# A change to a kernel

A Trainium2 kernel in raw Bass. Each change is traced through the code before it is run; then its result is given, and at the end why.

## The inputs

From the reference program:

~~~python
D_MODEL = 1024
BATCH = 1
SEQ = 256
DEPTH = 2
N_A_LAYERS = DEPTH // 2
N_B_LAYERS = DEPTH - N_A_LAYERS
RMS_EPS = 1e-6
RWKV_HEAD = 64
RWKV_HEADS = D_MODEL // RWKV_HEAD
LORA_DECAY = 64
LORA_AAA = 64
LORA_MV = 32
LORA_GATE = 160
LNX_EPS = 64e-5
ATT_HEAD = 64
HEADS_PER_GROUP = D_MODEL // ATT_HEAD
DILATED_GROUPS = ((128, 1), (512, 4), (2048, 16))
N_GROUPS = len(DILATED_GROUPS)
BLOCK = 128
ROPE_THETA = 10000.0
Q_WIDTH = N_GROUPS * HEADS_PER_GROUP * ATT_HEAD
O_WIDTH = HEADS_PER_GROUP * ATT_HEAD
D_FF = -(-8 * D_MODEL // (3 * 256)) * 256
kernel_name = "yoco_rwkv7_dilated_window_hybrid"
_drawn_inputs = setup_inputs
def setup_inputs(seed: int = 0) -> dict:
    key = jax.random.key(seed)
    ks = iter(jax.random.split(key, 64))
    D, NA, NB = D_MODEL, N_A_LAYERS, N_B_LAYERS
    nrm = lambda shape, scale: jax.random.normal(next(ks), shape, jnp.float32) * scale
    gain = lambda shape: 1.0 + nrm(shape, 0.02)
    return {
        "x": nrm((BATCH, SEQ, D), 1.0),
        "a_norm_g": gain((NA, D)),
        "a_mu": jax.random.uniform(next(ks), (NA, 6, D), jnp.float32),
        "a_w_r": nrm((NA, D, D), D ** -0.5),
        "a_w_k": nrm((NA, D, D), D ** -0.5),
        "a_w_v": nrm((NA, D, D), D ** -0.5),
        "a_w0": jax.random.uniform(next(ks), (NA, D), jnp.float32, -6.5, -1.5),
        "a_w1": nrm((NA, D, LORA_DECAY), D ** -0.5),
        "a_w2": nrm((NA, LORA_DECAY, D), 0.1 * LORA_DECAY ** -0.5),
        "a_a0": nrm((NA, D), 0.1),
        "a_a1": nrm((NA, D, LORA_AAA), D ** -0.5),
        "a_a2": nrm((NA, LORA_AAA, D), 0.5 * LORA_AAA ** -0.5),
        "a_v0": nrm((NA - 1, D), 0.1),
        "a_v1": nrm((NA - 1, D, LORA_MV), D ** -0.5),
        "a_v2": nrm((NA - 1, LORA_MV, D), 0.5 * LORA_MV ** -0.5),
        "a_g1": nrm((NA, D, LORA_GATE), D ** -0.5),
        "a_g2": nrm((NA, LORA_GATE, D), LORA_GATE ** -0.5),
        "a_k_k": 0.85 + nrm((NA, D), 0.05),
        "a_k_a": 1.0 + nrm((NA, D), 0.05),
        "a_r_k": -0.04 + nrm((NA, RWKV_HEADS, RWKV_HEAD), 0.02),
        "a_lnx_g": gain((NA, D)),
        "a_lnx_b": nrm((NA, D), 0.01),
        "a_w_o": nrm((NA, D, D), D ** -0.5),
        "kv_norm_g": gain((D,)),
        "w_kv": nrm((D, 2 * Q_WIDTH), D ** -0.5),
        "k_norm_g": gain((N_GROUPS, ATT_HEAD)),
        "b_norm_g": gain((NB, D)),
        "b_w_q": nrm((NB, D, Q_WIDTH), D ** -0.5),
        "b_q_norm_g": gain((NB, N_GROUPS, ATT_HEAD)),
        "b_w_o": nrm((NB, O_WIDTH, D), O_WIDTH ** -0.5),
        "f_norm_g": gain((DEPTH, D)),
        "f_w_gu": nrm((DEPTH, D, 2 * D_FF), D ** -0.5),
        "f_w_down": nrm((DEPTH, D_FF, D), D_FF ** -0.5),
    }
def setup_inputs(seed=0):
    import zlib
    import numpy as np
    out = dict(_drawn_inputs(seed))
    spreads = {}
    factors = {'a_w1': 8.0,
     'a_w2': 8.0,
     'a_lnx_g': 5.291,
     'a_lnx_b': 8.0,
     'kv_norm_g': 8.0,
     'k_norm_g': 8.0,
     'b_norm_g': 8.0,
     'b_q_norm_g': 8.0,
     'f_norm_g': 2.877}
    for name, (base, spread) in spreads.items():
        noise = np.random.default_rng([zlib.crc32(name.encode()), seed]).standard_normal(out[name].shape)
        drawn = base * np.exp(spread * noise) if base else spread * noise
        out[name] = __import__('jax').numpy.asarray(drawn.astype(out[name].dtype))
    for name, factor in factors.items():
        out[name] = (out[name] * factor).astype(out[name].dtype)
    return out
~~~

## The kernel

This version passes the check below. Parts that the changes do not touch are left out, as marked.

~~~python
import math
import numpy as np
import concourse.bass as bass
from concourse import mybir
from contextlib import ExitStack
F32 = mybir.dt.float32
I32 = mybir.dt.int32
F32R = mybir.dt.float32r
ALU = mybir.AluOpType
ACT = mybir.ActivationFunctionType
AX = mybir.AxisListType
P = 128
D, T = 1024, 256
KT, RT = D // P, T // P
HD = 64
LW, LG = 64, 160
FF = -(-8 * D // (3 * 256)) * 256
NF = FF // P
GROUPS = ((128, 1), (512, 4), (2048, 16))
NG = len(GROUPS)
KAPPA = math.exp(-0.5)
RMS_EPS, LNX_EPS = 1e-6, 64e-5
LEVELS = 7
NEG = -1e30
SCALE = HD ** -0.5
ROWS = ["mu0", "mu1", "mu2", "mu3", "mu4", "mu5", "w0", "a0", "k_k", "k_a", "r_k", "lnx_g", "lnx_b"]
NR = len(ROWS)
# ... lines 28 to 57 left out
CONSTS = constants()
CAT = {}
# ... lines 60 to 63 left out
NCONST = _at
def program(nc, ins, out):
    ctx = ExitStack()
    with ctx:
        def sb(name, shape, dt=F32):
            return ctx.enter_context(nc.sbuf_tensor(name, shape, dt))
        def sem(name):
            return ctx.enter_context(nc.semaphore(name))
# ... lines 72 to 83 left out
        WORK = 28000
# ... lines 85 to 91 left out
        work = first.enter_context(nc.sbuf_tensor("work", [P, WORK], F32))
        def C(name):
            a, n = CAT[name]
            return cst[:, a:a + n]
        ident, halves = C("ident"), C("halves")
        class Carve:
            def __init__(self, at=0):
                self.at = at
            def take(self, size, pattern=None, **k):
                v = work[:, self.at:self.at + size]
                self.at += size
                assert self.at <= WORK, self.at
                return v.rearrange(pattern, **k) if pattern else v
        bank = [ctx.enter_context(nc.psum_tensor(f"bank{i}", [P, 512], F32)) for i in range(3)]
        wide = ctx.enter_context(nc.psum_tensor("wide", [P, 1024], F32))
        bank += [wide[:, 0:512], wide[:, 512:1024]]
        wide2 = ctx.enter_context(nc.psum_tensor("wide2", [P, 1024], F32))
        bank += [wide2[:, 0:512], wide2[:, 512:1024]]
        bank += [ctx.enter_context(nc.psum_tensor("bank7", [P, 512], F32))]
        bank = [b[:, :] for b in bank]
        names = {}
        def S(name):
            if name not in names:
                names[name] = sem(name)
            return names[name]
# ... lines 117 to 119 left out
        M = work[:, 0:8 * 512].rearrange("p (u m t) -> p u m t", u=8, m=4)
# ... lines 121 to 130 left out
        cg = Carve(gat)
        Us = cg.take(8 * P, "p (u t) -> p u t", u=8)
        Uc = cg.take(8 * HD, "p (u t) -> p u t", u=8)
        Tc = cg.take(8 * HD, "p (u t) -> p u t", u=8)
        over_X = cg.take(8 * P)
        Xc = over_X[:, 0:8 * HD].rearrange("p (u t) -> p u t", u=8)
        ar = cg.take(8 * P, "p (n c m t) -> p n c m t", n=2, c=2, m=2)
        sz = cg.take(512, "p (n t) -> p n t", n=2)
        sa = cg.take(512, "p (n t) -> p n t", n=2)
        Gs = cg.take(4 * 129, "p (q t) -> p q t", q=4)
        Gc = cg.take(4 * 129, "p (q t) -> p q t", q=4)
        E1 = cg.take(4 * 129, "p (q t) -> p q t", q=4)
        En = sz.rearrange("p n t -> p (n t)")
        kkr = over_X[:, 0:512].rearrange("p (n t) -> p n t", n=2)
        sq = cg.take(512, "p (n t) -> p n t", n=2)
        nrm = cg.take(512)
        rn = over_X[:, 512:1024]
        kn = cg.take(512)
        t1 = cg.take(512, "p (n t) -> p n t", n=2)
        kT_ = cg.take(512, "p (n t) -> p n t", n=2)
        rkr = cg.take(512, "p (n t) -> p n t", n=2)
        bb = sq.rearrange("p n t -> p (n t)")
        kP = cg.take(512, "p (n t) -> p n t", n=2)
        bP = cg.take(512, "p (n t) -> p n t", n=2)
        vT = cg.take(512)
        gT = cg.take(512)
        bv = nrm
        Vn = cg.take(512, "p (c n i) -> p c n i", c=2, n=2)
        kPn = cg.take(256, "p (n i) -> p n i", n=2)
        bPn = cg.take(256, "p (n i) -> p n i", n=2)
        Zs = cg.take(256)
        UUs = cg.take(512, "p (c n i) -> p c n i", c=2, n=2)
        St = cg.take(256, "p (n i) -> p n i", n=2)
        oc = kkr.rearrange("p n t -> p (n t)")
        osq = kn
        on = cg.take(512, "p (c n i) -> p c n i", c=2, n=2)
        yT = cg.take(512, "p (n t) -> p n t", n=2)
        scratch0 = work[:, WORK - D:WORK]
        levels = C("levels").rearrange("p (l t) -> p l t", l=LEVELS - 1)
        BLK = (slice(0, HD), slice(HD, P))
        NGRP = D // 256
        WO_BANKS = (0, 1, 2, 7)
        EARLY = 3
        first.close()
        second = ExitStack()
        def sb2(name, shape, dt=F32):
            return second.enter_context(nc.sbuf_tensor(name, shape, dt))
        wsp = sb2("wsp", [P, 2, 2, 3072], F32R)
        hsp = sb2("hsp", [P, 2, KT * T], F32R)
        asp = sb2("asp", [P, 2, 2, T], F32R)
        fhn = sb2("fhn", [P, RT, D])
        sg = sb2("sg", [P, 2, T])
        am = sb2("am", [P, T])
        squared = sb2("squared", [P, D])
        PASSES = ((0, 0), (0, 1), (1, 0))
        gus = [wsp[:, b, :, 0:2048].rearrange("p s (k m n) -> p s k m n", k=KT, m=2) for b in range(2)]
        dns = [wsp[:, b, :, 2048:3072] for b in range(2)]
        raw = [ring[:, b * 3072:(b + 1) * 3072] for b in range(2)]
        hparts = hsp[:, :, :].rearrange("p s (k t) -> p s k t", k=KT)
        second.close()
        def sbv(name, shape):
            h = sb(name, shape)
            return h[tuple(slice(0, n) for n in shape)]
        hkq = ctx.enter_context(nc.sbuf_tensor("hkq", [P, 2, 2, KT * T], F32R))
        kparts, qparts = (hkq[:, w, :, :].rearrange("p s (k t) -> p s k t", k=KT) for w in range(2))
        rot = sbv("rot", [P, 2, 2, RT, NG, HD])
        qkg = sbv("qkg", [P, 2, NG, HD])
        asq = sbv("asq", [P, 384])
        akn, am1, am2 = (sbv(n, [P, NG, 2, HD]) for n in ("akn", "am1", "am2"))
        used = 2 * 2 * KT * T + 8 * RT // 2 * NG * HD + 2 * NG * HD + 384 + 3 * NG * 2 * HD
        sb("to_hsp", [P, 2 * 2 * 3072 - used])
        oT = sbv("oT", [P, KT, T])
        once = sbv("once", [P, 4608])
        ahn, ahn2 = (once[:, w * RT * D:(w + 1) * RT * D].rearrange("p (r d) -> p r d", r=RT) for w in range(2))
        akr = once[:, 0:1536].rearrange("p (j n) -> p j n", j=4)
        pr1, pT1 = (once[:, 1536 * (i + 1):1536 * (i + 2)].rearrange("p (h n) -> p h n", h=2) for i in range(2))
        pr0 = rows[:, 0:768].rearrange("p (h n) -> p h n", h=2)
        turned_qk = sbv("turned_qk", [P, 2 * NG * T])
        kTt, qTt = (turned_qk[:, w * NG * T:(w + 1) * NG * T].rearrange("p (g t) -> p g t", g=NG) for w in range(2))
        Vs = sbv("Vs", [P, RT, 384])
        HALF = KT // 2 * NG * P
        UNITS, RAWS = 6, 3
        wpj = ctx.enter_context(nc.sbuf_tensor("wpj", [P, 2, 2, HALF], F32R))
        pT0 = sbv("pT0", [P, 2, 384])
        pr, pT = (pr0, pr1), (pT0, pT1)
        SCORES = ((bank[2][:, 0:384], bank[7][:, 0:384]), (wide[:, 0:768], wide2[:, 0:768]))
        OUT = (bank[2][:, 384:512], bank[7][:, 384:512])
        QK = ((bank[7], bank[2]), (bank[3], bank[5]))
        rawh = [ring[:, i * HALF:(i + 1) * HALF] for i in range(RAWS)]
        asm = gsm
        MS, MV, RS = ([asm[:, a:a + 6] for a in at] for at in ((16, 40), (24, 52), (32, 58)))
        wo_v = wmix[:, :, :].rearrange("p a (b n) -> p (a b) n", n=D)
        s_ident, s_const, s_rows, s_lora = S("ident_loaded"), S("const_loaded"), S("rows_loaded"), S("lora_loaded")
        s_x = [S(f"x{r}_loaded") for r in range(RT)]
        s_gain = [S("gain0_loaded"), S("gain1_loaded")]
        s_wm = [S(f"wmix{i}_loaded") for i in range(4)]
        s_l2 = S("lora2_loaded")
        s_gu = [S(f"gate_up{i}_loaded") for i in range(2)]
        s_dn = [S(f"down{i}_loaded") for i in range(2)]
        s_raw = [S(f"projection_weights{i}_loaded") for i in range(RAWS)]
        s_wo, s_qkg, s_out = S("wo_loaded"), S("qk_gains_loaded"), S("stored")
        block = ctx.enter_context(nc.Block())
        @block.sync
        def _(sp):
            for r in range(RT):
                sp.dma_start(x[:, r, :], ins["x"][0][r * P:(r + 1) * P, :]).then_inc(s_x[r], 16)
            def load_gain(i, src):
                sp.dma_start(gain[:, i, :], src.partition_broadcast(P)).then_inc(s_gain[i], 16)
            sp.dma_start(ident, ins["const"][:, 0:P]).then_inc(s_ident, 16)
            load_gain(0, ins["a_norm_g"][0])
            sp.dma_start(rows[0:NR, :], ins["rows"]).then_inc(s_rows, 16)
            for dst, n in ((w1s, "a_w1"), (a1s, "a_a1"), (g1s, "a_g1")):
                sp.dma_start(dst, ins[n][0].rearrange("(k p) n -> p k n", p=P)).then_inc(s_lora, 16)
            cols = [ins[n][0].rearrange("(k p) n -> p k n", p=P) for n in ("a_w_r", "a_w_k", "a_w_v")]
            wo_rows = ins["a_w_o"][0].rearrange("(g n p) d -> g p n d", p=P, n=2)
            def load_mix(it):
                for i, free in ((1, "pe_k"), (0, "pe_r"), (2, "pe_v")):
                    if it is not None:
                        sp.wait_ge(S(free), it)
                    c0 = 0 if it is None else it * 256
                    sp.dma_start(wmix[:, i, :].rearrange("p (k n) -> p k n", k=KT),
                                 cols[i][:, :, bass.ds(c0, 256)]).then_inc(s_wm[i], 16)
                    if it is None and i == 1:
                        sp.dma_start(cst[:, P:NCONST], ins["const"][:, P:NCONST]).then_inc(s_const, 16)
                if it is not None:
                    sp.wait_ge(S("pe_z"), it * 2)
                    sp.wait_ge(S("pe_g"), it)
                c0 = 0 if it is None else it * 256
                sp.dma_start(w2s[:, :], ins["a_w2"][0][:, bass.ds(c0, 256)]).then_inc(s_l2, 16)
                sp.dma_start(a2s[:, :], ins["a_a2"][0][:, bass.ds(c0, 256)]).then_inc(s_l2, 16)
                sp.dma_start(g2s[:, 0, :], ins["a_g2"][0][0:P, bass.ds(c0, 256)]).then_inc(s_l2, 16)
                sp.dma_start(g2s[0:LG - P, 1, :], ins["a_g2"][0][P:LG, bass.ds(c0, 256)]).then_inc(s_l2, 16)
                if it is not None:
                    sp.wait_ge(S("pe_wo"), it * 4)
                sp.dma_start(wmix[:, 3, :].rearrange("p (n d) -> p n d", n=2),
                             wo_rows[0 if it is None else it]).then_inc(s_wm[3], 16)
            load_mix(None)
            load_gain(1, ins["f_norm_g"][0])
            for it in range(1, NGRP):
                load_mix(it)
            def load_ffn(layer, f, b, n, first):
                gu = ins["f_w_gu"][layer].rearrange("(k p) (m n) -> p m k n", p=P, m=2)
                if not first:
                    sp.wait_ge(S("dve_gu_lo"), n)
                for m in range(2):
                    sp.dma_start(raw[b][:, 0:2048].rearrange("p (k m n) -> p k m n", k=KT, m=2)[:, :, m, :],
                                 gu[:, m, :, bass.ds(f * P, P)]).then_inc(s_gu[b], 16)
                if not first:
                    sp.wait_ge(S("dve_dn_lo"), n)
                sp.dma_start(raw[b][:, 2048:3072], ins["f_w_down"][layer][bass.ds(f * P, P), :]).then_inc(s_dn[b], 16)
            def ffn(layer):
                base = layer * NF
                for b in range(2):
                    load_ffn(layer, b, b, None, True)
                with sp.Fori(1, NF // 2) as i:
                    for b in range(2):
                        done = i * 2 + (base + b - 1)
                        load_ffn(layer, i * 2 + b, b, done, False)
            ffn(0)
            sp.wait_ge(S("dve_hn"), 2 * RT)
            load_gain(0, ins["kv_norm_g"])
            load_gain(1, ins["b_norm_g"][0])
            kvw = ins["w_kv"].rearrange("(k p) (m g n) -> p m k g n", p=P, m=2, g=NG)
            qw = ins["b_w_q"][0].rearrange("(k p) (g n) -> p k g n", p=P, g=NG)
            srcs = [kvw[:, 0], qw, kvw[:, 1]]
            def load_half(p, u, fresh):
                if not fresh:
                    sp.wait_ge(S("dve_w_lo"), p * UNITS + (u + 1 - RAWS))
                c0 = p * P
                k0 = u % 2 * (KT // 2)
                for g in range(NG):
                    sp.dma_start(rawh[u % RAWS].rearrange("p (k g n) -> p k g n", g=NG, n=P)[:, :, g, :],
                                 srcs[u // 2][:, k0:k0 + KT // 2, g, bass.ds(c0, P)]).then_inc(s_raw[u % RAWS], 16)
            sp.wait_ge(S("dve_gu_lo"), NF)
            sp.wait_ge(S("dve_dn_lo"), NF)
# ... lines 306 to 326 left out
        def _(pe):
            def mm(o, a, b, start=True, stop=True):
                return pe.matmul(o, a, b, start=start, stop=stop)
            def turn_rows(src, n0):
                for r in range(RT):
                    pe.wait_ge(S(src[1]), n0 + r + 1)
                    for j in range(2):
                        for q in range(4):
                            k = 4 * j + q
                            m = pe.transpose(bank[2 * r + j][:, q * P:(q + 1) * P], src[0][:, r, k * P:(k + 1) * P], ident)
                        m.then_inc(S("pe_turned"), 1)
# ... lines 338 to 362 left out
            def project(b, i, src, name, quarters=range(4)):
                for n, k0 in ((v // 2, v % 2 * (KT // 2)) for v in quarters):
                    for k in range(k0, k0 + KT // 2):
                        w = wmix[:, i, :].rearrange("p (k n) -> p k n", k=KT)[:, k, n * P:(n + 1) * P]
                        m = mm(bank[b][:, n * T:(n + 1) * T], w, src[:, k, :], k == 0, k == KT - 1)
                if 3 in quarters:
                    m.then_inc(S(name), 1)
            def turn_output(it, chunks=range(2), b=2):
                pe.wait_ge(S("dve_on"), it * 2 + (chunks[-1] - 1))
                for n in range(2):
                    for c in chunks:
                        m = pe.transpose(bank[b][:, (2 * n + c) * P:(2 * n + c + 1) * P], on[:, c, n, :], ident)
                m.then_inc(S("pe_on"), 1)
            def product_o(it, tiles=range(RT), done=0):
                pe.wait_ge(S("dve_y"), it + done)
                if tiles[0] == 0:
                    pe.wait_ge(s_wm[3], it * 16)
                for r in tiles:
                    for j in range(2):
                        for n in range(2):
                            w = wmix[:, 3, :].rearrange("p (n d) -> p n d", n=2)[:, n, j * 512:(j + 1) * 512]
                            m = mm(bank[WO_BANKS[2 * r + j]], yT[:, n, r * P:(r + 1) * P], w, n == 0, n == 1)
                        m.then_inc(S("pe_wo"), 1)
            def group(it, behind=True, ahead=True):
                def next_keys(v):
                    if ahead:
                        if v == 0:
                            pe.wait_ge(s_wm[1], it * 16 + 32)
                        project(7, 1, xk, "pe_k", [v])
# ... lines 392 to 487 left out
                def hcols(v, u):
                    return v[:, u * HD:(u + 1) * HD]
# ... lines 490 to 528 left out
                m.then_inc(S("pe_o"), 1)
            pe.wait_ge(s_wm[1], 16)
            pe.wait_ge(S("dve_mix"), 1)
            project(7, 1, xk, "pe_k")
            pe.wait_ge(S("act_lora"), 4)
            pe.wait_ge(S("dve_mix"), 3)
            pe.wait_ge(s_const, 16)
            group(0, behind=False)
            for it in range(1, NGRP):
                group(it, ahead=it < NGRP - 1)
            turn_output(NGRP, [0])
            product_o(NGRP, [0])
            turn_output(NGRP, [1], 3)
            product_o(NGRP, [1], 1)
            def ffn(layer):
                base = layer * NF
                turn_rows((fhn, "dve_hn"), RT * (1 + layer))
                pe.wait_ge(S("dve_hsp"), 4 * (layer + 1))
                def gate_up(f, b, b_free=True):
                    pe.wait_ge(S("dve_gu_lo"), f + (base + 1))
                    if b_free:
                        pe.wait_ge(S("dve_act"), f + (base - 1))
                    for m_ in range(2):
                        o = bank[4 + b][:, m_ * T:(m_ + 1) * T]
                        for k in range(KT):
                            for n, (sw, sh) in enumerate(PASSES):
                                m = mm(o, gus[b][:, sw, k, m_, :], hparts[:, sh, k, :],
                                       k == 0 and n == 0, k == KT - 1 and n == 2)
                    m.then_inc(S("pe_gu"), 1)
                def down(f, b, first=False, last=False):
                    pe.wait_ge(S("dve_act"), f + (base + 1))
                    pe.wait_ge(S("dve_dn_lo"), f + (base + 1))
                    for r in range(RT):
                        for j in range(2):
                            for n, (sa_, sw) in enumerate(PASSES):
                                m = mm(bank[2 * r + j], asp[:, b, sa_, r * P:(r + 1) * P],
                                       dns[b][:, sw, j * 512:(j + 1) * 512], first and n == 0, last and n == 2)
                            if last:
                                m.then_inc(S("pe_sums"), 1)
                    if not last:
                        m.then_inc(S("pe_dn"), 1)
                gate_up(0, 0, False)
                gate_up(1, 1, False)
                down(0, 0, first=True)
                gate_up(2, 0)
                down(1, 1)
                with pe.Fori(1, NF // 2 - 1) as i:
                    gate_up(2 * i + 1, 1)
                    down(2 * i, 0)
                    gate_up(2 * i + 2, 0)
                    down(2 * i + 1, 1)
                f = NF - 2
                gate_up(f + 1, 1)
                down(f, 0)
                down(f + 1, 1, last=True)
            ffn(0)
            pe.wait_ge(S("dve_ffn"), 4)
            turn_rows((ahn, "dve_ahn"), 0)
            for r in range(RT):
                pe.wait_ge(S("dve_ahn"), RT + r + 1)
                for j in range(2):
                    for q in range(4):
                        k = 4 * j + q
                        m = pe.transpose(bank[4 + 2 * r + j][:, q * P:(q + 1) * P], ahn2[:, r, k * P:(k + 1) * P], ident)
                    m.then_inc(S("pe_turned"), 1)
            pe.wait_ge(S("dve_aturned"), 4)
            def heads(p, b):
                def project_half(u, tiles=range(RT)):
                    what, h = u // 2, u % 2
                    pe.wait_ge(S("dve_w_lo"), p * UNITS + (u + 1))
                    if u == 2 and b is None:
                        pe.wait_ge(S("dve_aturned"), 8)
                    src = qparts if what == 1 else kparts
                    for r in tiles:
                        if h == 0:
                            if what > 0:
                                pe.wait_ge(S("act_raw"), p * 4 + (2 * what - 1 + r))
                            elif b is not None:
                                pe.wait_ge(S("act_Vs"), b * 2 + (r + 1))
                        for k in range(KT // 2):
                            for n, (sh, sw) in enumerate(PASSES):
                                m = mm(bank[r][:, 0:384], src[:, sh, h * (KT // 2) + k, r * P:(r + 1) * P],
                                       wpj[:, h, sw, k * 384:(k + 1) * 384], h == 0 and k == 0 and n == 0,
                                       h == 1 and k == KT // 2 - 1 and n == 2)
                        m.then_inc(S("pe_half"), 1)
                def turn_qk(w, r):
                    pe.wait_ge(S("dve_kr"), p * 4 + (2 * w + r + 1))
                    if b is not None and w == 0 and r == 1:
                        pe.wait_ge(S("act_oT"), b * 2 + 1)
                    for g in range(NG):
                        m = pe.transpose(QK[w][r][:, g * P:(g + 1) * P], akr[:, 2 * w + r, g * P:(g + 1) * P], ident)
                    m.then_inc(S("pe_qkT"), 1)
                def scores(r):
                    if r == 0:
                        pe.wait_ge(S("act_qkT"), b * 4 + 4)
                        if b > 0:
                            pe.wait_ge(S("act_oT"), b * 2)
                    n = (r + 1) * P
                    for g in range(NG):
                        for h in range(2):
                            hp = slice(h * HD, (h + 1) * HD)
                            m = mm(SCORES[r][h][:, g * n:(g + 1) * n], qTt[hp, g, r * P:(r + 1) * P], kTt[hp, g, 0:n])
                            if g == NG - 1:
                                m.then_inc(S("pe_s"), 1)
                def turn_p(r):
                    for h in range(2):
                        pe.wait_ge(S("dve_pn"), b * 4 + (2 * r + h + 1))
                        for j in range(NG * (r + 1)):
                            m = pe.transpose(SCORES[r][h][:, j * P:(j + 1) * P], pr[r][:, h, j * P:(j + 1) * P], ident)
                        m.then_inc(S("pe_pT"), 1)
                def weigh(r):
                    pe.wait_ge(S("act_pT"), b * 4 + (2 * r + 2))
                    if r == 1 and p is not None:
                        pe.wait_ge(S("act_qkT"), p * 4 + 1)
                    n = NG * (r + 1)
                    for j in range(n):
                        g, s = j // (r + 1), j % (r + 1)
                        for h in range(2):
                            m = mm(OUT[r][h * HD:(h + 1) * HD, :], Vs[:, s, g * P + h * HD:g * P + (h + 1) * HD],
                                   pT[r][:, h, j * P:(j + 1) * P], j == 0, j == n - 1)
                    m.then_inc(S("pe_o2"), 1)
                A, B = p is not None, b is not None
                if A: project_half(0)
                if B: scores(0)
                if A: project_half(1)
                if B: scores(1)
                if A: project_half(2)
                if B: turn_p(0)
                if A: project_half(3)
                if B: weigh(0); turn_p(1)
                if A: turn_qk(0, 0); turn_qk(0, 1); project_half(4)
                if B: weigh(1)
                if A: project_half(5)
                if A: turn_qk(1, 0); turn_qk(1, 1)
            heads(0, None)
            for p in range(1, KT):
                heads(p, p - 1)
            heads(None, KT - 1)
            pe.wait_ge(s_wo, 16)
            pe.wait_ge(S("act_oT"), 2 * KT)
            for r in range(RT):
                for j in range(2):
                    for k in range(KT):
                        m = mm(bank[2 * r + j], oT[:, k, r * P:(r + 1) * P], wo_v[:, k, j * 512:(j + 1) * 512], k == 0, k == KT - 1)
                    m.then_inc(S("pe_awo"), 1)
            ffn(1)
        @block.scalar
        def _(act):
            def A(o, i, f, **k):
                return act.activation(o, i, f, **k)
            def squares(n, scratch, rows_ready=None, count=0):
                for r in range(RT):
                    if n == 0:
                        act.wait_ge(s_x[r], 16)
                    if rows_ready:
                        act.wait_ge(S(rows_ready), count + 2 * (r + 1))
                    if n or r:
                        act.wait_ge(S("act_ss"), n * RT + r)
                    A(scratch, x[:, r, :], ACT.Square, accum_out=small[:, r:r + 1]).then_inc(S("act_ss"), 1)
            squares(0, scratch0)
            def turned(dst, b0, n0, done):
                for r in range(RT):
                    act.wait_ge(S("pe_turned"), n0 + 2 * r + 2)
                    A(dst[:, 4:8, r * P:(r + 1) * P], bank[b0 + 2 * r + 1].rearrange("p (q t) -> p q t", q=4), ACT.Copy).then_inc(S(done), 1)
            turned(hT, 0, 0, "act_turned")
            act.wait_ge(S("pe_lora"), 1)
            A(tw[0:LW, :], bank[0][0:LW, 0:T], ACT.Tanh).then_inc(S("act_lora"), 1)
            act.wait_ge(S("pe_lora"), 2)
            A(ta[0:LW, :], bank[1][0:LW, 0:T], ACT.Copy).then_inc(S("act_lora"), 1)
            act.wait_ge(S("pe_lora"), 3)
            A(tg[:, 0, :], bank[2][:, 0:T], ACT.Sigmoid).then_inc(S("act_lora"), 1)
            A(tg[0:LG - P, 1, :], bank[3][0:LG - P, 0:T], ACT.Sigmoid).then_inc(S("act_lora"), 1)
            def pgc(n, name):
                i = ROWS.index(name)
                return pg[:, n, i:i + 1]
            def square_output(it, c):
                act.wait_ge(S("dve_oc"), it * 2 + (c - 1))
                A(osq[:, c * T:(c + 1) * T], oc[:, c * T:(c + 1) * T], ACT.Square).then_inc(S("act_osq"), 1)
            def group(it, behind=True):
                if behind:
                    square_output(it, 1)
                act.wait_ge(S("dve_pg"), it + 1)
                act.wait_ge(S("pe_z"), it * 2 + 1)
                for n in range(2):
                    m = A(sz[:, n, :], bank[0][:, n * T:(n + 1) * T], ACT.Sigmoid, bias=pgc(n, "w0"))
                m.then_inc(S("act_sz"), 1)
                act.wait_ge(S("pe_z"), it * 2 + 2)
                for n in range(2):
                    m = A(sa[:, n, :], bank[1][:, n * T:(n + 1) * T], ACT.Sigmoid, bias=pgc(n, "a0"))
                m.then_inc(S("act_sa"), 1)
                act.wait_ge(S("pe_k"), it + 1)
                if behind:
                    act.wait_ge(S("dve_on"), it * 2)
                for n in range(2):
                    A(kkr[:, n, :], bank[7][:, n * T:(n + 1) * T], ACT.Copy, scale=pgc(n, "k_k"))
                    m = A(sq[:, n, :], bank[7][:, n * T:(n + 1) * T], ACT.Square, scale=pgc(n, "k_k"))
                m.then_inc(S("act_sq"), 1)
                act.wait_ge(S("dve_G"), it + 1)
                A(E1[:, :, :], Gc[:, :, :], ACT.Exp, scale=-KAPPA).then_inc(S("act_E"), 1)
                A(En.rearrange("p (q t) -> p q t", q=4), Gc[:, :, 1:129], ACT.Exp, scale=KAPPA).then_inc(S("act_E"), 1)
                A(gsm[:, 2:4], gsm[:, 0:2], ACT.Exp, scale=-KAPPA).then_inc(S("act_E"), 1)
                act.wait_ge(S("dve_ssm"), it + 1)
                A(nrm, rn, ACT.Sqrt).then_inc(S("act_nrm"), 1)
                act.wait_ge(S("pe_g"), it + 1)
                if behind:
                    act.wait_ge(S("dve_y"), it)
                A(gT, bank[5], ACT.Copy).then_inc(S("act_g"), 1)
                act.wait_ge(S("pe_tk"), it + 1)
                A(kPn.rearrange("p n i -> p (n i)"), bank[1][:, 0:256], ACT.Copy)
                A(bPn.rearrange("p n i -> p (n i)"), bank[1][:, 256:512], ACT.Copy).then_inc(S("act_kn"), 1)
                act.wait_ge(S("pe_v"), it + 1)
                A(vT, bank[6], ACT.Copy).then_inc(S("act_v"), 1)
                act.wait_ge(S("pe_tv"), it + 1)
                A(Vn.rearrange("p c n i -> p (c n i)"), bank[6], ACT.Copy).then_inc(S("act_vn"), 1)
                act.wait_ge(S("pe_z0"), it + 1)
                A(Zs, bank[6][:, 0:256], ACT.Copy).then_inc(S("act_z"), 1)
                lo, up = BLK
                for q in range(2):
                    act.wait_ge(S("pe_T"), it * 2 + q + 1)
                    A(Tc[lo, 4 * q:4 * q + 4, :], bank[4 + q][lo, 0:256].rearrange("p (u t) -> p u t", u=4), ACT.Copy).then_inc(S("act_T"), 1)
# ... lines 749 to 764 left out
                def gu_hi(f, b, n):
                    act.wait_ge(s_gu[b], n * 32)
                    A(wsp[:, b, 0, 0:2048], raw[b][:, 0:2048], ACT.Copy).then_inc(S("act_gu_hi"), 1)
                def dn_hi(f, b, n, used=True):
                    act.wait_ge(s_dn[b], n * 16)
                    if used:
                        act.wait_ge(S("pe_dn"), f + (layer * (NF - 1) - 1))
                    A(wsp[:, b, 0, 2048:3072], raw[b][:, 2048:3072], ACT.Copy).then_inc(S("act_dn_hi"), 1)
                def silu(f, b):
                    act.wait_ge(S("pe_gu"), f + (base + 1))
                    A(sg[:, b, :], bank[4 + b][:, 0:T], ACT.Silu).then_inc(S("act_sg"), 1)
                n0 = layer * (NF // 2)
                gu_hi(0, 0, n0 + 1)
                gu_hi(1, 1, n0 + 1)
                dn_hi(0, 0, n0 + 1, False)
                squares((1, 3)[layer], squared[:, :], ("dve_xadd", "dve_awo")[layer], (4 * NGRP - 4, 0)[layer])
                for r in range(RT):
                    for j in range(2):
                        act.wait_ge(S("pe_turned"), (4, 16)[layer] + 2 * r + j + 1)
                        A(hparts[:, 0, 4 * j:4 * j + 4, r * P:(r + 1) * P],
                          bank[2 * r + j].rearrange("p (q t) -> p q t", q=4), ACT.Copy).then_inc(S("act_hsp"), 1)
                def tile(f, b, n, n2, more=True, used=True):
                    silu(f, b)
                    if more:
                        gu_hi(f + 2, b, n2)
                    dn_hi(f + 1, 1 - b, n, used)
                tile(0, 0, n0 + 1, n0 + 2, used=False)
                tile(1, 1, n0 + 2, n0 + 2)
                with act.Fori(1, NF // 2 - 1) as i:
                    tile(2 * i, 0, i + (n0 + 1), i + (n0 + 2))
                    tile(2 * i + 1, 1, i + (n0 + 2), i + (n0 + 2))
                n = n0 + NF // 2
                tile(NF - 2, 0, n, None, more=False)
                silu(NF - 1, 1)
            ffn(0)
            def rows_hi(parts, b0, n0):
                for i in range(4):
                    act.wait_ge(S("pe_turned"), n0 + i + 1)
                    r, j = i // 2, i % 2
                    A(parts[:, 0, 4 * j:4 * j + 4, r * P:(r + 1) * P],
                      bank[b0 + i].rearrange("p (q t) -> p q t", q=4), ACT.Copy).then_inc(S("act_aturned"), 1)
            def half_hi(p, u, used=True):
                act.wait_ge(s_raw[u % RAWS], p * (32 * 3) + 16 * NG * (u // RAWS + 1))
                if used:
                    act.wait_ge(S("pe_half"), p * (2 * UNITS) + 2 * (u - 1))
                A(wpj[:, u % 2, 0, :], rawh[u % RAWS], ACT.Copy).then_inc(S("act_w_hi"), 1)
            half_hi(0, 0, False)
            half_hi(0, 1, False)
            squares(2, turned_qk[:, 0:D], "dve_ffn")
            rows_hi(kparts, 0, 8)
            rows_hi(qparts, 4, 12)
            def heads(p, b, follow=True):
                def copy_raw(w, r):
                    act.wait_ge(S("pe_half"), p * (2 * UNITS) + (4 * w + r + 3))
                    A(akr[:, 2 * w + r, :], bank[r][:, 0:384], ACT.Copy).then_inc(S("act_raw"), 1)
                def square(w, r):
                    act.wait_ge(S("act_raw"), p * 4 + (2 * w + r + 1))
                    if b is not None or w or r:
                        act.wait_ge(S("dve_ass"), p * 4 + (2 * w + r))
                    A(asq, akr[:, 2 * w + r, :], ACT.Square).then_inc(S("act_asq"), 1)
                def probs(r, h):
                    i = 2 * r + h
                    act.wait_ge(S("dve_nm"), b * 4 + (i + 1))
                    A(pr[r][:, h, :], pr[r][:, h, :], ACT.Exp, bias=asm[:, 4 + i:5 + i], scale=SCALE,
                      accum_out=asm[:, 8 + i:9 + i]).then_inc(S("act_p"), 1)
                def copy_p(r, h):
                    act.wait_ge(S("pe_pT"), b * 4 + (2 * r + h + 1))
                    A(pT[r][:, h, :], SCORES[r][h], ACT.Copy).then_inc(S("act_pT"), 1)
                def copy_qk(w, dst):
                    for r in range(RT):
                        act.wait_ge(S("pe_qkT"), p * 4 + (2 * w + r + 1))
                        A(dst[:, :, r * P:(r + 1) * P], QK[w][r][:, 0:384].rearrange("p (g t) -> p g t", g=3),
                          ACT.Copy).then_inc(S("act_qkT"), 1)
                def copy_v(r):
                    act.wait_ge(S("pe_half"), p * (2 * UNITS) + (r + 11))
                    A(Vs[:, r, :], bank[r][:, 0:384], ACT.Copy).then_inc(S("act_Vs"), 1)
                def copy_o(r):
                    act.wait_ge(S("pe_o2"), b * 2 + (r + 1))
                    A(oT[:, b, r * P:(r + 1) * P], OUT[r], ACT.Copy).then_inc(S("act_oT"), 1)
                X, B = p is not None, b is not None
                if X: half_hi(p, 2)
                if B: probs(0, 0); probs(0, 1)
                if X: copy_raw(0, 0); square(0, 0); copy_raw(0, 1); square(0, 1); half_hi(p, 3)
                if B: probs(1, 0); probs(1, 1)
                if X: half_hi(p, 4)
                if B: copy_p(0, 0); copy_p(0, 1)
                if X: copy_raw(1, 0); copy_raw(1, 1); square(1, 0)
                if B: copy_o(0); copy_p(1, 0); copy_p(1, 1)
                if X: half_hi(p, 5); square(1, 1); copy_qk(0, kTt)
                if X and follow: half_hi(p + 1, 0)
                if B: copy_o(1)
                if X: copy_v(0); copy_v(1); copy_qk(1, qTt)
                if X and follow: half_hi(p + 1, 1)
            heads(0, None)
            for p in range(1, KT - 1):
                heads(p, p - 1)
            heads(KT - 1, KT - 2, follow=False)
            heads(None, KT - 1)
            ffn(1)
        @block.vector
        def _(dve):
            def tt(o, a, b, op):
                return dve.tensor_tensor(o, a, b, op)
            def stt(o, a, s, b, op0, op1):
                return dve.scalar_tensor_tensor(o, a, s, b, op0, op1)
            chain = S("dve_step")
            class Seq:
                def __init__(self, base=0):
                    self.n = base
                    self.per = 0
                    self.it = None
                def start(self, it, per):
                    self.it, self.per, self.k = it, per, 0
                def mark(self, m):
                    m.then_inc(chain, 1)
                    if self.it is None:
                        self.n += 1
                    else:
                        self.k += 1
                def sync(self):
                    if self.it is None:
                        dve.wait_ge(chain, self.n)
                    else:
                        dve.wait_ge(chain, self.it * self.per + (self.n + self.k))
                def end(self, count):
                    assert self.k == self.per, (self.k, self.per)
                    self.n += count * self.per
                    self.it = None
            q = Seq()
            def step(m):
                q.mark(m)
                q.sync()
            step(dve.memset(onec[:, :], 1.0))
            dve.memset(mhalf[:, :], -0.5).then_inc(S("dve_mhalf"), 1)
            def scale_rows(o, gi, count, r, name):
                dve.wait_ge(s_gain[gi], count)
                stt(o[:, r, :], x[:, r, :], small[:, 4 + r:5 + r], gain[:, gi, :], ALU.mult, ALU.mult).then_inc(S(name), 1)
            def norm(n, o, name, gi, count):
                for r in range(RT):
                    dve.wait_ge(S("act_ss"), n * RT + r + 1)
                    dve.tensor_scalar(small[:, 2 + r:3 + r], small[:, r:r + 1], 1.0 / D, RMS_EPS, ALU.mult, ALU.add).then_inc(S("dve_ms"), 1)
                    dve.wait_ge(S("pool_rs"), n * RT + r + 1)
                    scale_rows(o, gi, count, r, name)
            def turned(dst, b0, n0, done):
                for r in range(RT):
                    dve.wait_ge(S("pe_turned"), n0 + 2 * r + 1)
                    dve.tensor_copy(dst[:, 0:4, r * P:(r + 1) * P], bank[b0 + 2 * r].rearrange("p (q t) -> p q t", q=4)).then_inc(S(done), 1)
            norm(0, hn, "dve_hn", 0, 16)
            dve.wait_ge(S("pe_par"), 1)
            step(dve.tensor_copy(par[:, :, :], bank[7][:, 0:KT * NR].rearrange("p (k n) -> p k n", k=KT)))
            ka = ROWS.index("k_a")
            step(dve.tensor_scalar(omk[:, :], par[:, :, ka], -1.0, 1.0, ALU.mult, ALU.add))
            turned(hT, 0, 0, "dve_turned")
            dve.wait_ge(S("dve_turned"), 2)
            def difference(k0):
                ks = slice(k0, k0 + KT // 2)
                dve.tensor_scalar(dT[:, ks, 0:1], hT[:, ks, 0:1], -1.0, None, ALU.mult)
                step(tt(dT[:, ks, 1:T], hT[:, ks, 0:T - 1], hT[:, ks, 1:T], ALU.subtract))
            def mix(i, dst, name, k0=0, n=KT):
                for k in range(k0, k0 + n):
                    m = stt(dst[:, k, :], dT[:, k, :], par[:, k, i:i + 1], hT[:, k, :], ALU.mult, ALU.add)
                m.then_inc(S(name), 1)
            difference(0)
            mix(1, xs[0], "dve_xs", 0, KT // 2)
            dve.wait_ge(S("act_turned"), 2)
            difference(KT // 2)
            mix(1, xs[0], "dve_xs", KT // 2, KT // 2)
            mix(4, xs[1], "dve_xs")
            mix(5, xs[2], "dve_xs")
            for i, dst in ((2, xk), (0, xr), (3, xv)):
                mix(i, dst, "dve_mix")
            dve.wait_ge(S("dve_mix"), 3)
            dve.wait_ge(S("pe_lora"), 3)
            q.mark(dve.memset(work[:, 0:8 * 512], 0.0))
            q.mark(dve.memset(Us[HD:P, :, 0:HD], 0.0))
            step(dve.memset(Gs[:, :, 0:1], 0.0))
            dve.wait_ge(s_const, 16)
            tri_f = C("tri").rearrange("p (m t) -> p m t", m=4)
            step(dve.tensor_copy(trib[:, :, :], tri_f))
            def pgc(n, name):
                i = ROWS.index(name)
                return pg[:, n, i:i + 1]
            def v4(a):
                return a.rearrange("p (q t) -> p q t", q=4)
            def flat(a):
                return a.rearrange("p n t -> p (n t)")
# ... lines 951 to 965 left out
            def gate_output(it, c=None):
                cut = slice(0, T) if c is None else slice(c * P, (c + 1) * P)
                b = 3 if c == 1 else 2
                dve.wait_ge(S("pe_on"), it + (c or 0))
                for n in range(2):
                    m = dve.tensor_scalar(yT[:, n, cut], bank[b].rearrange("p (n t) -> p n t", n=2)[:, n, cut], pl[:, n, 0:1], pl[:, n, 1:2], ALU.mult, ALU.add)
                step(m)
                y, bo, ga = yT[:, :, cut], *(v.rearrange("p (n t) -> p n t", n=2)[:, :, cut] for v in (bv, gT))
                step(tt(y, y, bo, ALU.add))
                tt(y, y, ga, ALU.mult).then_inc(S("dve_y"), 1)
            def add_output(it, quarters=range(4)):
                for i in quarters:
                    dve.wait_ge(S("pe_wo"), it * 4 + (i - 3))
                    xv_ = x[:, i // 2, (i % 2) * 512:(i % 2 + 1) * 512]
                    tt(xv_, bank[WO_BANKS[i]], xv_, ALU.add).then_inc(S("dve_xadd"), 1)
# ... lines 981 to 1028 left out
                def turn_blocks(h):
                    dve.transpose(Tc[:, 4 * h:4 * h + 4, :].rearrange("p u t -> p (u t)"),
                                  Uc[:, 4 * h:4 * h + 4, :].rearrange("p u t -> p (u t)")).then_inc(S("dve_T"), 1)
# ... lines 1032 to 1078 left out
            def low_part(dst, src, hi, done):
                tt(dst, src, hi.bitcast(F32), ALU.subtract).then_inc(S(done), 1)
            def gu_lo(f, b, base):
                dve.wait_ge(S("act_gu_hi"), f + (base + 1))
                low_part(wsp[:, b, 1, 0:2048], raw[b][:, 0:2048], wsp[:, b, 0, 0:2048], "dve_gu_lo")
            def dn_lo(f, b, base):
                dve.wait_ge(S("act_dn_hi"), f + (base + 1))
                low_part(wsp[:, b, 1, 2048:3072], raw[b][:, 2048:3072], wsp[:, b, 0, 2048:3072], "dve_dn_lo")
            def half_lo(p, u):
                dve.wait_ge(S("act_w_hi"), p * UNITS + (u + 1))
                low_part(wpj[:, u % 2, 1, :], rawh[u % RAWS], wpj[:, u % 2, 0, :], "dve_w_lo")
# ... lines 1090 to 1098 left out
                def product(f, b, later=True):
                    if later:
                        dve.wait_ge(S("dve_act"), f + base)
                    dve.wait_ge(S("act_sg"), f + (base + 1))
                    step(tt(am[:, :], sg[:, b, :], bank[4 + b][:, T:2 * T], ALU.mult))
                    step(dve.tensor_copy(asp[:, b, 0, :], am[:, :]))
                    low_part(asp[:, b, 1, :], am[:, :], asp[:, b, 0, :], "dve_act")
# ... lines 1106 to 1112 left out
                def tile(f, b, more=True, later=True):
                    product(f, b, later)
                    if more:
                        gu_lo(f + 2, b, base)
                    dn_lo(f + 1, 1 - b, base)
# ... lines 1118 to 1135 left out
            def rows_lo(parts, b0, n0):
                for i in range(4):
                    dve.wait_ge(S("act_aturned"), n0 + i + 1)
                    r, j = i // 2, i % 2
                    part = [parts[:, s_, 4 * j:4 * j + 4, r * P:(r + 1) * P] for s_ in range(2)]
                    low_part(part[1], bank[b0 + i].rearrange("p (q t) -> p q t", q=4), part[0], "dve_aturned")
# ... lines 1142 to 1156 left out
            def heads(p, b, follow=True):
                def mean_squares(w, r):
                    j = 2 * w + r
                    dve.wait_ge(S("act_asq"), p * 4 + (j + 1))
                    dve.tensor_reduce(MS[j % 2], asq.rearrange("p (g d) -> p g d", g=6), AX.X, ALU.add).then_inc(S("dve_ass"), 1)
                    dve.wait_ge(S("dve_ass"), p * 4 + (j + 1))
                    dve.tensor_scalar(MV[j % 2], MS[j % 2], 1.0 / HD, RMS_EPS, ALU.mult, ALU.add).then_inc(S("dve_av"), 1)
                def norm_rotate(w, r):
                    j = 2 * w + r
                    dve.wait_ge(S("pool_ars"), p * 4 + (j + 1))
                    rs = RS[j % 2].rearrange("p (g o) -> p g o", o=1).broadcast_to([P, 6, HD])
                    tt(akn.rearrange("p g h d -> p (g h) d"), akr[:, j, :].rearrange("p (g d) -> p g d", g=6),
                       rs, ALU.mult).then_inc(S("dve_kn"), 1)
                    dve.wait_ge(S("dve_kn"), p * 4 + (j + 1))
                    cosb = rot[:, w, 0, r, :, :].rearrange("p g (o d) -> p g o d", o=1).broadcast_to([P, NG, 2, HD])
                    q.mark(tt(am1[:, :, :, :], akn[:, :, :, :], cosb, ALU.mult))
                    for c, d in ((0, 32), (32, 0)):
                        sinb = rot[:, w, 1, r, :, c:c + 32].rearrange("p g (o d) -> p g o d", o=1).broadcast_to([P, NG, 2, 32])
                        m = tt(am2[:, :, :, c:c + 32], akn[:, :, :, d:d + 32], sinb, ALU.mult)
                    step(m)
                    tt(akr[:, j, :], am1.rearrange("p g h d -> p (g h d)"), am2.rearrange("p g h d -> p (g h d)"), ALU.add).then_inc(S("dve_kr"), 1)
                def mask_max(r, h):
                    i = 2 * r + h
                    dve.wait_ge(S("pe_s"), b * 4 + (i + 1))
                    dve.memset(asm[:, 48 + i:49 + i], 0.0)
                    dve.tensor_tensor_reduce(pr[r][:, h, :], SCORES[r][h], C(f"mask{r}"), 1.0, 3.0 * NEG, ALU.add, ALU.max,
                                             asm[:, i:i + 1]).then_inc(S("dve_sm"), 1)
                    dve.wait_ge(S("dve_sm"), b * 4 + (i + 1))
                    dve.tensor_scalar(asm[:, 4 + i:5 + i], asm[:, i:i + 1], -SCALE, None, ALU.mult).then_inc(S("dve_nm"), 1)
                def normalise(r):
                    dve.wait_ge(S("act_p"), b * 4 + (2 * r + 2))
                    dve.reciprocal(asm[:, 12 + 2 * r:14 + 2 * r], asm[:, 8 + 2 * r:10 + 2 * r]).then_inc(S("dve_rden"), 1)
                    dve.wait_ge(S("dve_rden"), b * 2 + (r + 1))
                    for h in range(2):
                        i = 2 * r + h
                        dve.tensor_scalar(pr[r][:, h, :], pr[r][:, h, :], asm[:, 12 + i:13 + i], None, ALU.mult).then_inc(S("dve_pn"), 1)
                X, B = p is not None, b is not None
                if B: mask_max(0, 0); mask_max(0, 1)
                if X: half_lo(p, 2)
                if B: normalise(0)
                if B: mask_max(1, 0); mask_max(1, 1)
                if X: mean_squares(0, 0); half_lo(p, 3)
                if X: mean_squares(0, 1)
                if B: normalise(1)
                if X: half_lo(p, 4)
                if X: norm_rotate(0, 0); norm_rotate(0, 1); half_lo(p, 5)
                if X: mean_squares(1, 0); mean_squares(1, 1); norm_rotate(1, 0); norm_rotate(1, 1)
                if X and follow: half_lo(p + 1, 0); half_lo(p + 1, 1)
            heads(0, None)
            for p in range(1, KT - 1):
# ... lines 1207 to 1218 left out
            def root(dst, src, n):
                return pool.tensor_tensor(dst, src, mhalf[:, 0:n], ALU.pow)
            def norm_root(n):
                for r in range(RT):
                    pool.wait_ge(S("dve_ms"), n * RT + r + 1)
                    root(small[:, 4 + r:5 + r], small[:, 2 + r:3 + r], 1).then_inc(S("pool_rs"), 1)
# ... lines 1225 to 1236 left out
ROW_INPUTS = ["a_mu", "a_w0", "a_a0", "a_k_k", "a_k_a", "a_r_k", "a_lnx_g", "a_lnx_b"]
INS = ["x", "a_norm_g", "a_w_r", "a_w_k", "a_w_v", "a_w1", "a_w2", "a_a1", "a_a2", "a_g1", "a_g2", "a_w_o", "kv_norm_g", "w_kv", "k_norm_g",
       "b_norm_g", "b_w_q", "b_q_norm_g", "b_w_o", "f_norm_g", "f_w_gu", "f_w_down"]
def kernel(**inputs):
# ... lines 1241 to 1246 left out
    for name in INS + ["const", "rows"]:
        a = {"const": table, "rows": rows}.get(name)
        if a is None:
            a = np.ascontiguousarray(inputs[name])
        arrays[f"in_{name}"] = a
        args[name] = nc.dram_tensor(f"in_{name}", a.shape, mybir.dt.from_np(a.dtype), kind="ExternalInput").ap()
    out = nc.dram_tensor("out", (1, T, D), F32, kind="ExternalOutput").ap()
# ... lines 1254 to 1257 left out
~~~

## The check

Each version is built for the chip and then run in the instruction-level simulator with its race detector on. The run must end, and the outputs must be finite and agree with the reference within bounds. A version can fail by a data race, a semaphore race, a deadlock, NaN or inf, wrong values, a read of memory that it has not written, or a refusal by the build. The simulator fills memory that was never written with NaN and refuses most reads of bytes that still belong to an earlier tile.

## Change 1, to the kernel above

~~~diff
--- before.py
+++ after.py
@@ -656,9 +656,8 @@
                 if B: turn_p(0)
                 if A: project_half(3)
                 if B: weigh(0); turn_p(1)
-                if A: turn_qk(0, 0); turn_qk(0, 1); project_half(4)
+                if A: project_half(4); turn_qk(0, 0); turn_qk(0, 1); project_half(5)
                 if B: weigh(1)
-                if A: project_half(5)
                 if A: turn_qk(1, 0); turn_qk(1, 1)
             heads(0, None)
             for p in range(1, KT):
@@ -852,8 +851,9 @@
                 if B: copy_o(0); copy_p(1, 0); copy_p(1, 1)
                 if X: half_hi(p, 5); square(1, 1); copy_qk(0, kTt)
                 if X and follow: half_hi(p + 1, 0)
+                if X: copy_v(0); copy_v(1)
                 if B: copy_o(1)
-                if X: copy_v(0); copy_v(1); copy_qk(1, qTt)
+                if X: copy_qk(1, qTt)
                 if X and follow: half_hi(p + 1, 1)
             heads(0, None)
             for p in range(1, KT - 1):
~~~

### Trace

1. The diff, hunk by hunk.
   - PE `heads`: `project_half(4)` moves ahead of `turn_qk(0, 0); turn_qk(0, 1)`. `project_half(5)` moves ahead of `weigh(1)`. Touched: banks 0, 1, 2, 7; `wpj`, `akr`, `Vs`, `pT`; `pe_half`, `pe_qkT`, `pe_o2`.
   - ACT `heads`: `copy_v(0); copy_v(1)` move ahead of `copy_o(1)`, while `copy_qk(1, qTt)` stays after it. Touched: banks 0, 1, 7; `Vs`, `oT`; `act_Vs`, `act_oT`.

2. Can `project_half(4)` start before the turns? It waits `dve_w_lo` at `p * UNITS + 5` and `act_raw` at `p * 4 + 3`, then `p * 4 + 4`. For p=1 these are 11, 7 and 8. On DVE `half_lo(p, 4)` stands before `norm_rotate(0, 0)` and needs `half_hi(p, 4)`, which waits `pe_half` 12+6=18, the end of unit 2. `copy_raw(1, 1)` needs `pe_half` 12+8=20, the end of unit 3. None of these needs `pe_qkT`, so the wait can be met.

3. Can `project_half(5)` deadlock now that it precedes `weigh(1)`? It needs `dve_w_lo` 12 for p=1, from `half_lo(p, 5)` after `norm_rotate(0, 1)`. `half_hi(p, 5)` waits `pe_half` 20 and stands on ACT after `copy_p(1, 1)`, whose producer `turn_p(1)` is still earlier on PE. `weigh(1)` then waits `act_qkT` `p * 4 + 1`, from `copy_qk(0, kTt)`, fed by `turn_qk(0, 0)` earlier on PE. No cycle appears. In p=0 the B parts are absent, and in the last call the A parts are.

4. Do the turns collide in PSUM? `QK[0]` is banks 7 and 2. `weigh(0)` has already waited `act_pT` `b * 4 + 2`, so `SCORES[0]` has been copied out. `turn_qk(0, 1)` waits `act_oT` `b * 2 + 1`, which covers `OUT[0]` in bank 2. The open accumulation of units 4 and 5 lies in banks 0 and 1. The Trainium skill's PSUM page ties the bits that a first matmul clears to its own bank, so transposes into banks 7 and 2 leave that sum alone.

5. Does moving `copy_v` damage bank 0 or 1? `copy_v(r)` waits `pe_half` at `p * 12 + (r + 11)`: 23 and 24 for p=1, the two tile ends of unit 5. The next `project_half(0)` waits `act_Vs` at `b * 2 + (r + 1)`. The source banks are guarded on both sides.

6. What about the destination `Vs`? Writer: `A(Vs[:, r, :], bank[r][:, 0:384], ACT.Copy)`, the values of pair p. Reader: `weigh(1)`, with `Vs[:, s, g * P + h * HD:...]` for s=0 and s=1, needing the values of pair b=p-1. There is one `Vs` of shape `[P, RT, 384]`, with no slot for the pair.
   - Old order: PE issued `weigh(1)` before `project_half(5)`, so `pe_half` 23 came from a matmul after the whole of `weigh(1)`. That page says matmuls start and complete in program order, so the count covered the reads. `copy_o(1)`, waiting `pe_o2`, also stood before `copy_v` on ACT.
   - New order: unit 5 raises `pe_half` to 23 and 24 before `weigh(1)` is issued, and `copy_v` precedes `copy_o(1)`. Both guards are gone.

7. Does any other wait order them, in either direction? First trip with both parts: `heads(1, 0)`. ACT, after `half_hi(2, 0)` (which waits `pe_half` 12+10=22), needs only 23 to write `Vs[:, 0, :]` and 24 to write `Vs[:, 1, :]`. PE in `weigh(1)` waits `act_pT` 4 and `act_qkT` 5. Both are raised on ACT before `copy_v`, and neither proves that `copy_v` finished or that it is held back. `act_Vs` is awaited only by `project_half(0)` of the next pair. Writes and reads of the same SBUF bytes are therefore unordered. If ACT wins, pair 0's second row tile is weighed with pair 1's values. The same holds at p=4 and p=7. `heads(None, KT - 1)` has no `copy_v` and is clean.

8. Remaining places. `weigh(0)` also reads `Vs`, but it precedes unit 5 on PE and is covered by `pe_half`. `copy_qk(1, qTt)` waits on `turn_qk(1, ...)`, which still follows `weigh(1)`. `half_hi(p + 1, 1)` waits `pe_half` `(p + 1) * 12`, the end of unit 5, before reusing `wpj[:, 1]`. The left-out lines are not on these PE and ACT paths.

9. Weighing: the semaphore counts still agree and no deadlock shows. The one fault is the write of `Vs` by `copy_v` against its read by `weigh(1)`, unordered on every schedule from `heads(1, 0)` on. Wrong values could follow from it, but with the race detector on, the forecast is a data race in SBUF reported first.

Verdict before the run: it fails with a data race (chance of passing: 3 in 100).

### Result

The version failed with a data race.

~~~text
RaceCondition: Single-core race (core 0)
WRITE(Vs) without proper synchronization with prior op READ(Vs) which is PE instruction #3039, but this WRITE is only synchronized with PE instructions through #3026.
Prior Instruction I-2764 :  PE Matmult wait:S[act_qkT]>=5 out=[dt.float32@bank7_set+384:[[512, 64], [1, 128]]] in=[dt.float32@once_set+3072:[[4608, 128], [1, 128]], dt.float32@Vs_set:[[768, 128], [1, 64]]] start_tensor_calc=True stop_tensor_calc=False tile_size=(128, 64) tile_position=(0, 0) 
Current Instruction I-5094 : ACT Activation wait:S[pe_half]>=23 out=[dt.float32@Vs_set:[[768, 128], [1, 384]]] in=[dt.float32@bank0_set:[[512, 128], [1, 384]], 0, 1, 0] func=ActivationFunctionType.Copy  update:S[act_Vs]++1
~~~

## Trying a fix

Step 6 found it and step 7 confirmed it. The WRITE is copy_v's Vs copy at pe_half 23; the READ, PE #3039, is weigh(1)'s matmul at act_qkT 5, past the covered #3026. copy_v itself needs pe_o2 at b * 2 + 2, which keeps the moved lines.

~~~diff
--- before.py
+++ after.py
@@ -836,4 +836,6 @@
                           ACT.Copy).then_inc(S("act_qkT"), 1)
                 def copy_v(r):
+                    if b is not None:
+                        act.wait_ge(S("pe_o2"), b * 2 + 2)
                     act.wait_ge(S("pe_half"), p * (2 * UNITS) + (r + 11))
                     A(Vs[:, r, :], bank[r][:, 0:384], ACT.Copy).then_inc(S("act_Vs"), 1)
~~~

The last matmul of weigh(1) raises pe_o2 to b * 2 + 2, so both Vs row tiles are read before either copy. Its own needs, act_pT 4 and act_qkT 5 at p=1, are raised on ACT before copy_v, so no cycle forms. The next scores(0) still waits act_oT for the later copy_o(1) in bank 7. The remaining risk is a second fault in the reordered PE work that the first one hid; it looks small. Chance of passing: 91 in 100.

The patched version passed the check.

The run confirms that the added `pe_o2` wait cures the fault in the simulator; the patched version was not run on a chip. Both moves of the change stay. What is given up is any overlap of `copy_v` with `weigh(1)`. Because `copy_v(0)` already waits for the whole of `weigh(1)`, the same wait in `copy_v(1)` adds no order. No other printed line writes `Vs`, and the check found no second fault.

## Why change 1 failed

The rule is in the code and the message: a semaphore count covers only the PE work up to its increment, so `pe_half` cannot stand for reads issued after it. Before the change two things protected `Vs`: `weigh(1)` stood before `project_half(5)` on PE, and `copy_o(1)` stood before `copy_v` on ACT.

A chip could be harmed too: the Trainium skill's architecture page calls unsynchronised access to the same memory by two engines a real hazard, so `weigh(1)` could use the next pair's values.

The trace in hindsight. Steps 6 and 7 decided it, and they hold. Step 7's `act_pT` 4, its `act_qkT` 5 and the earlier `half_hi(2, 0)` wait of 22 recount correctly. The message settles that the two accesses are unordered, and the patched version shows that one wait on `pe_o2` is enough for the check. That bears out step 3 as well: unit 5 can precede `weigh(1)` without a deadlock. The possible wrong values of step 9 were not observed. Step 8 set the left-out lines aside without needing them for the finding.

To carry over. When a producer's matmuls are moved ahead of a reader of a single buffer on the same engine, recheck every wait on that producer's semaphore that had also stood for the reader being finished, and the copy order on the writing engine that backed it up.
